# A change to a kernel

A Trainium2 kernel in raw Bass. Each change is traced through the code before it is run; then its result is given, and at the end why.

## The inputs

From the reference program:

~~~python
D_MODEL = 1024
BATCH = 1
SEQ = 128
DEPTH = 2
DEC_BATCH = 1
DEC_SEQ = 512
PAST_LEN = 128
GRID_W = 64
D_MIX = D_MODEL
D_ATTN = D_MIX // 2
D_CONV = D_MIX - D_ATTN
N_HEADS = 4
HEAD_DIM = D_ATTN // (2 * N_HEADS)
V_DIM = 2 * HEAD_DIM
CONV_W = 3
D_FF = 2816
ROPE_BASE = 10000.0
EPS = 1e-6
Q_BLOCK = 128
N_MOD = 6
D_IN = 3 * D_ATTN + 3 * D_CONV
SPLITS = (D_ATTN, 2 * D_ATTN, 3 * D_ATTN, 3 * D_ATTN + D_CONV, 3 * D_ATTN + 2 * D_CONV)
kernel_name = 'hybrid_diffattn_shortconv_dit_step'
_drawn_inputs = setup_inputs
def setup_inputs(seed: int = 0) -> dict:
    key = jax.random.key(seed)
    ks = jax.random.split(key, 24)
    f32 = jnp.float32
    nrm = lambda k, shape, s: jax.random.normal(k, shape, f32) * s
    return {
        'x_prompt': nrm(ks[0], (BATCH, SEQ, D_MODEL), 1.0),
        'x_sample': nrm(ks[1], (DEC_BATCH, DEC_SEQ, D_MODEL), 1.0),
        'cache_k': nrm(ks[2], (DEC_BATCH, DEPTH, PAST_LEN, N_HEADS, 2, HEAD_DIM), 1.0),
        'cache_v': nrm(ks[3], (DEC_BATCH, DEPTH, PAST_LEN, N_HEADS, V_DIM), 1.0),
        'c': nrm(ks[4], (DEC_BATCH, D_MODEL), 1.0),
        'c_ctx': nrm(ks[5], (D_MODEL,), 1.0),
        'w_mod': nrm(ks[6], (DEPTH, D_MODEL, N_MOD * D_MODEL), D_MODEL ** -0.5),
        'b_mod': nrm(ks[7], (DEPTH, N_MOD * D_MODEL), 0.02),
        'norm1_g': 1.0 + nrm(ks[8], (DEPTH, D_MODEL), 0.02),
        'w_in': nrm(ks[9], (DEPTH, D_MODEL, D_IN), D_MODEL ** -0.5),
        'q_norm_g': 1.0 + nrm(ks[10], (DEPTH, HEAD_DIM), 0.02),
        'k_norm_g': 1.0 + nrm(ks[11], (DEPTH, HEAD_DIM), 0.02),
        'lambda_q1': nrm(ks[12], (DEPTH, HEAD_DIM), 0.1),
        'lambda_k1': nrm(ks[13], (DEPTH, HEAD_DIM), 0.1),
        'lambda_q2': nrm(ks[14], (DEPTH, HEAD_DIM), 0.1),
        'lambda_k2': nrm(ks[15], (DEPTH, HEAD_DIM), 0.1),
        'subln_g': 1.0 + nrm(ks[16], (DEPTH, V_DIM), 0.02),
        'conv_w': nrm(ks[17], (DEPTH, CONV_W, D_CONV), CONV_W ** -0.5),
        'conv_norm_g': 1.0 + nrm(ks[18], (DEPTH, D_CONV), 0.02),
        'w_out': nrm(ks[19], (DEPTH, D_MIX, D_MODEL), D_MIX ** -0.5),
        'norm2_g': 1.0 + nrm(ks[20], (DEPTH, D_MODEL), 0.02),
        'w_up': nrm(ks[21], (DEPTH, D_MODEL, 2 * D_FF), D_MODEL ** -0.5),
        'ffn_conv_w': nrm(ks[22], (DEPTH, CONV_W, 2 * D_FF), CONV_W ** -0.5),
        'w_down': nrm(ks[23], (DEPTH, D_FF, D_MODEL), D_FF ** -0.5),
    }
def setup_inputs(seed=0):
    import zlib
    import numpy as np
    out = dict(_drawn_inputs(seed))
    spreads = {}
    factors = {'norm1_g': 2.932,
     'q_norm_g': 8.0,
     'lambda_q1': 3.171,
     'lambda_q2': 4.166,
     'lambda_k2': 5.615,
     'subln_g': 6.35,
     'conv_norm_g': 5.401,
     'norm2_g': 3.163}
    for name, (base, spread) in spreads.items():
        noise = np.random.default_rng([zlib.crc32(name.encode()), seed]).standard_normal(out[name].shape)
        drawn = base * np.exp(spread * noise) if base else spread * noise
        out[name] = __import__('jax').numpy.asarray(drawn.astype(out[name].dtype))
    for name, factor in factors.items():
        out[name] = (out[name] * factor).astype(out[name].dtype)
    return out
~~~

## The kernel

This version passes the check below. Parts that the changes do not touch are left out, as marked.

~~~python
import math
from contextlib import ExitStack
import concourse.bass as bass
import numpy as np
from concourse import mybir
F32 = mybir.dt.float32
F32R = mybir.dt.float32r
ALU = mybir.AluOpType
ACT = mybir.ActivationFunctionType
AX = mybir.AxisListType
ds = bass.ds
P = 128
D = 1024
KT = D // P
DEPTH = 2
SEQ, DEC, PAST = 128, 512, 128
NH, HD, VD = 4, 64, 128
D_ATTN = D_CONV = 512
FF = 2816
NMOD = 6
GRID_W = 64
EPS = 1e-6
SCALE = HD ** -0.5
T = 644
HALF = T // 2
C_PROMPT, C_SAMPLE = 1, 130
TOK_TILES = [C_PROMPT] + [C_SAMPLE + P * i for i in range(DEC // P)]
NT = len(TOK_TILES)
PIECES = [(C_PROMPT, SEQ, 0, C_PROMPT, 0), (C_SAMPLE, HALF - C_SAMPLE, 0, C_SAMPLE, 1),
          (HALF, C_SAMPLE + DEC - HALF, 1, 0, 1)]
TILE_CUTS = [(t, max(c0, h * HALF) - c0, min(c0 + P, (h + 1) * HALF) - max(c0, h * HALF), h, max(c0 - h * HALF, 0))
             for t, c0 in enumerate(TOK_TILES) for h in range(2) if max(c0, h * HALF) < min(c0 + P, (h + 1) * HALF)]
B_RMS = [(5, 6), (5, 6), (3, 4)]
B_SUM, C_SUM = 6, 400
N_KEY = PAST + DEC
TILE_SEQ = [0] + [1] * (DEC // P)
K_PROMPT, K_PAST, K_SAMPLE = 0, SEQ, SEQ + PAST
UC = 256
SLOT = KT * UC
QC, KH = 512, KT // 2
C_U, O_U, G_U = 6, 12, 16
N_SPLIT = 18
SPLIT_SLOT = N_SPLIT // 2
# ... lines 44 to 51 stand in the diff
BLK = KH * P
DW = 2 * P
MOD_PRE = 8
MOD_LAYER = 24
RAW_SLOT = N_SPLIT // 2
RAW_PRE = 0
MOD_PRE_G, MOD_LAYER_G = MOD_PRE // 2, MOD_LAYER // 2
NORM1, MIXN = 2 * KT, 2 * 4
NORMED = NORM1 + MIXN
LAG = 3
QUAD = 32
LAST = DEPTH - 1
POOL_FULL = 2
GAP_A = [10] * LAST + [6]
def load_order(l):
    order = []
    for n in range(2, N_SPLIT):
        if l == LAST and n == O_U + 2:
            order.append(("gap", 0))
        order.append(("split", n))
        if 3 <= n < 7:
            order.append(("pair", n - 1))
        elif l < LAST and n >= O_U + 2:
            order.append(("pair", n - O_U + 4))
    if l < LAST:
        order.append(("gap", 0))
    return order
ORDER = [load_order(l) for l in range(DEPTH)]
def pair_home(l, h):
    if h == GAP_A[l] + 1:
        return "x"
    return "t" if h >= 6 and h % 2 == 0 else "p"
def pair_landed(l, h):
    homes = [(i, j) for i in range(DEPTH) for j in range(2, GAP_A[i] + 2) if pair_home(i, j) == pair_home(l, h)]
    return 32 * (homes.index((l, h)) + 1)
B11, B12, B21, B22, T1, T2, T3 = range(7)
T4 = B12
BANKS = [(0, 1, 2), (3, 4, 5)]
B_GATE = [[(0, 1), (5, 6)], [(2, 3), (4, 7)]]
def chunk_of(g):
    return max(c for c in range(len(CHUNKS)) if CH0[c] <= g)
def s_gates(c):
    return [g for g in range(CH0[c], CH0[c] + CHUNKS[c]) if g not in CLASSIC]
def bank_set(g):
    step = sum(len(s_gates(c)) - 1 for c in range(chunk_of(g)))
    return (step + g - s_gates(chunk_of(g))[0]) % 2
def down_banks(c, m):
    last = bank_set(s_gates(c)[-1])
    other = BANKS[1 - last][0:2]
    return [other, (2, 5), BANKS[last][0:2]][m % 3]
def a22_block(g):
    return 7 - (g - s_gates(chunk_of(g))[0]) % 2
def s1_block(g):
    return (8, 1)[(g - s_gates(chunk_of(g))[0]) % 2]
S_GATES = [g for g in range(N_GATE) if g not in CLASSIC]
def su(l, g):
    return S_LAYER * l + S_GATES.index(g)
def loaded(l, g, b):
    if b >= 6 or b == 1:
        return 16 * (sum(b in (a22_block(j), s1_block(j)) for j in S_GATES) * l
                     + sum(b in (a22_block(j), s1_block(j)) for j in S_GATES if j <= g))
    return 16 * (su(l, g) + 1)
def summed(l, g):
    return 16 * (su(l, g) + 1)
def dm(l, c, m):
    return 8 * (len(CHUNKS) * l + c) + m
def dq(l, c, q):
    return 2 * (len(CHUNKS) * l + c) + q // 2
V_BMOD, V_N1, V_N2, V_CONV, V_CNG, V_SUB, V_FFN = 0, 48, 56, 64, 76, 80, 128
V_FT = 2 * FF // P
V_N = V_FFN + 3 * V_FT
ROUNDS = NH * NT
HALVES = 24
N_SMALL = 8
N_ROWS = 10
YT_BANKS = [6, 7, 0, 1, 3, 4, 2, 5, 6, 7]
YT_EARLY = 3
YT_WAITS = {0: 4, 2: 6, 4: 7, NT: KT}
OT_BANKS = [2, 3, 4, 0, 1]
MOD_BANK = 7
PRE_SLOT = {0: 0, 4: 2, 1: 1, 5: 3, 2: 4, 6: 5, 3: 6, 7: 7}
def mod_bank(l, h):
    return 2 if l is not None and h == GAP_A[l] + 1 else MOD_BANK
def sum_bank(l, h):
    return 4 if l and h == 1 else mod_bank(l, h)
LAM_INIT = [0.8 - 0.6 * math.exp(-0.3 * i) for i in range(DEPTH)]
def hybrid_step(nc, x_prompt, x_sample, cache_k, cache_v, c_sample, c_ctx, w_mod, b_mod, norm1_g, w_in, q_norm_g,
                k_norm_g, lambda_q1, lambda_k1, lambda_q2, lambda_k2, subln_g, conv_w, conv_norm_g, w_out,
                norm2_g, w_up, ffn_conv_w, w_down, ident_in, rope_in, y_prompt, y_sample, new_k, new_v):
    ctx = ExitStack()
    with ctx:
        def sb(name, shape, dt=F32, scope=None):
            return (scope or ctx).enter_context(nc.sbuf_tensor(name, shape, dt))
        def sem(name):
            return ctx.enter_context(nc.semaphore(name))
        x = sb("x", [P, KT, T])
        raw_all = sb("raw_all", [P, 9 * BLK])
        early = ExitStack()
        pre_w = sb("pre_w", [P, MOD_PRE // 2, SLOT], scope=early)
        early.close()
        w_hi = sb("w_hi", [P, 2, SLOT], F32R)
        w_lo = sb("w_lo", [P, 2, SLOT], F32R)
        rms5 = sb("rms5", [P, NT])
        rms5b = sb("rms5b", [P, NT])
        ssq = sb("ssq", [P, T])
        sq = sb("sq", [P, T])
        diag = sq
        tmp = sb("tmp", [P, 2, T])
        ident = sb("ident", [P, P])
        ones = sb("ones", [P, P])
        junk = sb("junk", [P, VD])
        rope = sb("rope", [P, 2, 4, HD])
        vecs = sb("vecs", [P, DEPTH, V_N])
        modv = sb("modv", [P, NMOD, KT, 2])
        gain = sb("gain", [P, KT, 2])
        cT = sb("cT", [P, KT, QUAD])
        mod_row = sb("mod_row", [P, 2 * UC])
        qkg = sb("qkg", [P, 2, DEPTH, HD])
        neglam = sb("neglam", [P, DEPTH])
        lam_s = sb("lam_s", [P, 4])
        eps = sb("eps", [P, 1])
        st8 = sb("st8", [P, 2, 8])
        mx = sb("mx", [P, 2, 2])
        nbias = sb("nbias", [P, 2, 2])
        sums = sb("sums", [P, 2, 2])
        rec = sb("rec", [P, 2, 2])
        ssq_o = sb("ssq_o", [P, ROUNDS])
        vrow = sb("vrow", [P, DEPTH, 3, P], scope=early)
        crow = sb("crow", [P, P], scope=early)
        brow = sb("brow", [1, 768], scope=early)
        lamb = sb("lamb", [P, 4, DEPTH, HD], scope=early)
        lamp = sb("lamp", [P, 2, DEPTH, HD], scope=early)
        xsq = sb("xsq", [P, NT, D], scope=early)
        early.close()
        mix = ExitStack()
        h_hi = sb("h_hi", [P, KT, T], F32R, scope=mix)
        h_lo = sb("h_lo", [P, KT, T], F32R, scope=mix)
        first = ExitStack()
        mod_q = sb("mod_q", [P, 4, SLOT], scope=first)
        first.close()
        aT = sb("aT", [P, N_KEY], scope=mix)
        rope_q = sb("rope_q", [P, 2, 2, 4, HD], scope=mix)
        qT = sb("qT", [P, NH, NT * P], scope=mix)
        kT = sb("kT", [P, NH, K_SAMPLE + DEC], scope=mix)
        v = sb("v", [P, 6, D_ATTN], scope=mix)
        pair = ExitStack()
        mod_p = sb("mod_p", [P, 2, SLOT], scope=pair)
        pair.close()
        cgb = sb("cgb", [P, 2, T], scope=mix)
        tap = tmp
        y = sb("y", [P, 4, T], scope=mix)
        sb("pair_rest", [P, 2 * SLOT - 6 * T], scope=mix)
        norm = ExitStack()
        hn = sb("hn", [P, 4, T], scope=norm)
        norm.close()
        prep = ExitStack()
        qraw = sb("qraw", [P, 2, D_ATTN], scope=prep)
        qn = sb("qn", [P, NT, D_ATTN], scope=prep)
        rt = sb("rt", [P, 2, D_ATTN], scope=prep)
        kc = sb("kc", [P, D_ATTN], scope=prep)
        prep.close()
        stage = ExitStack()
        xin = sb("xin", [P, NT, D], scope=stage)
        stage.close()
        att = ExitStack()
        probs = sb("probs", [P, 2, 2, N_KEY], scope=att)
        o = sb("o", [P, ROUNDS, VD], scope=att)
        att.close()
        mix.close()
        last_out = ExitStack()
        yo = sb("yo", [P, NT, D], scope=last_out)
        last_out.close()
        mlp = ExitStack()
        hc_hi = sb("hc_hi", [P, KH, 4, HALF], F32R, scope=mlp)
        hc_lo = sb("hc_lo", [P, KH, 4, HALF], F32R, scope=mlp)
        early_gap = ExitStack()
        mod_t = sb("mod_t", [P, 2, SLOT], scope=early_gap)
        early_gap.close()
        ht_hi = sb("ht_hi", [P, KH, 3, HALF], F32R, scope=mlp)
        ht_lo = sb("ht_lo", [P, KH, 3, HALF], F32R, scope=mlp)
        gap = ExitStack()
        mod_x = sb("mod_x", [P, 2, SLOT], scope=gap)
        gap.close()
        ub = sb("ub", [P, 2, T], scope=mlp)
        cen = tmp
        gt = sb("gt", [P, T], scope=mlp)
        s1 = sb("s1", [P, HALF], scope=mlp)
        u2 = sb("u2", [P, HALF], scope=mlp)
        p5 = sb("p5", [P, HALF], scope=mlp)
        ub_held = sb("ub_held", [P, 2, T], scope=mlp)
        plain = ExitStack()
# ... lines 243 to 249 stand in the diff
        probsT = ps[:, 5:7, :].rearrange("p b n -> p (b n)")
        tmp_h = tmp[:, :, :].rearrange("p a (b n) -> p (a b) n", n=HALF)
        xf = x[:, :, :].rearrange("p t n -> p (t n)")
        raw = raw_all[:, 0:2 * SLOT].rearrange("p (b n) -> p b n", b=2)
        raw_f = raw_all[:, :]
        raw_b = raw_all[:, :].rearrange("p (b n) -> p b n", n=BLK)
        whi_f, wlo_f = (t[:, :, :].rearrange("p b n -> p (b n)") for t in (w_hi, w_lo))
        whi_b, wlo_b = (t.rearrange("p (b n) -> p b n", n=BLK) for t in (whi_f, wlo_f))
        hb_hi, hb_lo = (t[:, :, :, :].rearrange("p k s n -> p k (s n)") for t in (hc_hi, hc_lo))
        hfv = hfull[:, :, :].rearrange("p k (h n) -> p k h n", h=2)
        mf = modv[:, :, :, :].rearrange("p v t s -> p (v t s)")
        raw_full = [sem("raw_full0"), sem("raw_full1")]
        pre_full = [sem("pre_full%d" % u) for u in range(MOD_PRE)]
        hi_done = [sem("hi_done0"), sem("hi_done1")]
        split_full = [sem("split_full0"), sem("split_full1")]
        unit_done = [sem("unit_done0"), sem("unit_done1")]
        mod_used = sem("mod_used")
        row_read, modT_full, mod_ready = sem("row_read"), sem("modT_full"), sem("mod_ready")
        c_in, small_in, rows_in, rope_full, xp_in, kv_in, out_done = (
            sem(s) for s in ("c_in", "small_in", "rows_in", "rope_full", "xp_in", "kv_in", "out_done"))
        part_in = [sem("part_in0"), sem("part_in1")]
        part_hi, part_lo = sem("part_hi"), sem("part_lo")
        id_in, rows_copied, halves_ready = sem("id_in"), sem("rows_copied"), sem("halves_ready")
        xs_in = [sem("xs_in0"), sem("xs_in1")]
        bank3_first = sem("bank3_first")
        sq_added, y_out = sem("sq_added"), sem("y_out")
        const_ready, silu_c, setup_full, setup_read = (sem("const_ready"), sem("silu_c"), sem("setup_full"),
                                                       sem("setup_read"))
        lam_ready, lam_exp, cT_ready = sem("lam_ready"), sem("lam_exp"), sem("cT_ready")
        xT_full, xT_read = sem("xT_full"), sem("xT_read")
        x_ready, sq_ready, ssq_ready = sem("x_ready"), sem("sq_ready"), sem("ssq_ready")
        stat_full, rms_ready = sem("stat_full"), sem("rms_ready")
        sum_ready = sem("sum_ready")
        diag_ready, rb_full = sem("diag_ready"), sem("rb_full")
        tmp_ready, hh_ready, h_ready = sem("tmp_ready"), sem("hh_ready"), sem("h_ready")
        qkv_full, qkv_read, qsq_ready, qsum_ready, qrms_ready, qk_ready, qkT_full, qkT_read, v_ready = (
            sem(s) for s in ("qkv_full", "qkv_read", "qsq_ready", "qsum_ready", "qrms_ready", "qk_ready",
                             "qkT_full", "qkT_read", "v_ready"))
        nk_out = sem("nk_out")
        conv_full, cg_read, xb_read = sem("conv_full"), sem("cg_read"), sem("xb_read")
        qk_full, max_ready, exp_done, a_ready, aT_full, aT_ready, pv_full, o_read = (
            sem(s) for s in ("qk_full", "max_ready", "exp_done", "a_ready", "aT_full", "aT_ready", "pv_full",
                             "o_read"))
        orms_ready, on_ready, oT_full, oT_hi, oT_read, mix_ready = (
            sem(s) for s in ("orms_ready", "on_ready", "oT_full", "oT_hi", "oT_read", "mix_ready"))
        out_full = sem("out_full")
        xr_ready, hh2_ready, h2_ready, tsum_ready, thi_ready, t_ready = (
            sem(s) for s in ("xr_ready", "hh2_ready", "h2_ready", "tsum_ready", "thi_ready", "t_ready"))
        modq_full, v_in = [sem("modq_full%d" % u) for u in range(4)], sem("v_in")
        modx_full, modt_full, modp_full = sem("modx_full"), sem("modt_full"), sem("modp_full")
        hf_ready, hp_ready, tap0_ready = sem("hf_ready"), sem("hp_ready"), sem("tap0_ready")
        blk_full = [sem("blk_full%d" % b) for b in range(9)]
        sum_full = {b: sem("sum_full%d" % b) for b in (1, 2, 4)}
        sum5_ready = sem("sum5_ready")
        up_hi = [sem("up_hi%d" % i) for i in range(4)]
        up_lo = [sem("up_lo%d" % i) for i in range(4)]
        dn_full, dn_hi, dn_lo = ([sem("%s%d" % (s, i)) for i in range(2)] for s in ("dn_full", "dn_hi", "dn_lo"))
        prod_done, gate_read = sem("prod_done"), sem("gate_read")
        s1_ready, p5_ready, u2_ready = sem("s1_ready"), sem("p5_ready"), sem("u2_ready")
        c11_ready, c12_ready, c21_ready, c22_ready = (sem(s) for s in ("c11_ready", "c12_ready", "c21_ready",
                                                                       "c22_ready"))
        cen_ready, taps_ready, silu_ready, gm_ready, gh_ready, g_ready = (
            sem(s) for s in ("cen_ready", "taps_ready", "silu_ready", "gm_ready", "gh_ready", "g_ready"))
        dn_done, dn_read = sem("dn_done"), sem("dn_read")
# ... lines 314 to 330 left out
        def _(sp):
# ... lines 332 to 367 left out
            for l in range(DEPTH):
# ... lines 369 to 388 left out
                    return (l, j + 8) if j < 16 else (l + 1, j - 16)
                def mod_pair(h):
                    if h == 6:
                        sp.wait_ge(o_read, ROUNDS * (l + 1))
                    elif h == 7:
                        sp.wait_ge(mix_ready, MIXN * (l + 1))
                    else:
                        free_of_mod(2 * h - (2 if h > 7 else 0))
                    buf, full = (mod_t, modt_full) if pair_home(l, h) == "t" else (mod_p, modp_full)
                    for i in range(2):
                        layer, unit = mod_source(2 * h + i)
                        sp.dma_start(buf[:, i, :].rearrange("p (t n) -> p t n", n=UC),
                                     w_mod_v[:, layer * KT:(layer + 1) * KT, unit * UC:(unit + 1) * UC]
                                     ).then_inc(full, 16)
                def gap_first():
                    sp.wait_ge(o_read, ROUNDS * (l + 1))
                    if l < LAST:
                        free_of_mod(2 * 9)
                    for i in range(2):
                        layer, unit = mod_source(2 * GAP_A[l] + i)
                        sp.dma_start(mod_t[:, i, :].rearrange("p (t n) -> p t n", n=UC),
                                     w_mod_v[:, layer * KT:(layer + 1) * KT, unit * UC:(unit + 1) * UC]
                                     ).then_inc(modt_full, 16)
                def gap_second():
                    sp.wait_ge(mix_ready, MIXN * (l + 1))
                    for i in range(2):
                        layer, unit = mod_source(2 * GAP_A[l] + 2 + i)
                        sp.dma_start(mod_x[:, i, :].rearrange("p (t n) -> p t n", n=UC),
                                     w_mod_v[:, layer * KT:(layer + 1) * KT, unit * UC:(unit + 1) * UC]
                                     ).then_inc(modx_full, 16)
                if l:
                    sp.wait_ge(dn_lo[1], dq(l - 1, len(CHUNKS) - 1, 3) + 1)
                    split_unit(1)
                for kind, n in ORDER[l]:
                    if l == 0 and (kind, n) == ("split", 3):
                        sp.wait_ge(mod_used, 6)
                        first_mods(0, (0, 1))
                    elif l == 0 and (kind, n) == ("pair", 2):
                        sp.wait_ge(mod_used, 8)
                        first_mods(0, (2, 3))
                    if kind == "gap":
                        gap_first()
                    elif kind == "pair":
                        mod_pair(n)
                    else:
                        free_of_split(n - 2)
                        if n < G_U:
                            split_unit(n)
                        else:
                            gate_unit(n % 2, CLASSIC[n - G_U])
                if l < LAST:
                    free_of_mod(2 * 10)
                gap_second()
                def free_of_slot0():
                    free_of_split(G_U)
                def block(b, row, half, g):
                    sp.dma_start(raw_f[:, BLK * b:BLK * (b + 1)].rearrange("p (t n) -> p t n", n=P),
                                 w_up_v[:, l * KT + KH * half:l * KT + KH * (half + 1),
                                        row * FF + g * P:row * FF + (g + 1) * P]).then_inc(blk_full[b], 16)
                def up_blocks(g):
                    n, c = su(l, g), chunk_of(g)
                    i = g - s_gates(c)[0]
                    if i >= 2:
                        sp.wait_ge(up_lo[3], n - 1)
                    elif c == 0:
                        free_of_split(G_U + 1)
                    elif i == 0:
                        sp.wait_ge(up_lo[3], n)
                    block(a22_block(g), 1, 1, g)
                    if i >= 2:
                        sp.wait_ge(up_lo[0], n - 1)
                        sp.wait_ge(sum_full[2], 16 * (n - 1))
                    elif i == 0 and n:
                        sp.wait_ge(up_lo[0], n)
                        sp.wait_ge(sum_full[2], 16 * n)
                    elif c == 0 and i:
                        free_of_slot0()
                    block(s1_block(g), 1, 0, g)
                    if i:
                        sp.wait_ge(up_lo[0], n)
                        sp.wait_ge(sum_full[4], 16 * n)
                    elif c == 0:
                        free_of_slot0()
                    else:
                        sp.wait_ge(dn_lo[0], dq(l, c - 1, 2) + 1)
                    block(0, 0, 0, g)
                    if i:
                        sp.wait_ge(up_lo[1], n)
                        sp.wait_ge(sum5_ready, n)
                    block(2, 0, 0, g)
                    block(3, 0, 1, g)
                    if i:
                        sp.wait_ge(up_lo[2], n)
                    elif c:
                        sp.wait_ge(dn_lo[1], dq(l, c - 1, 3) + 1)
                    block(4, 1, 0, g)
                    block(5, 0, 1, g)
                def down_block(c, q):
                    last = s_gates(c)[-1]
                    if q == 0:
                        sp.wait_ge(up_lo[1], su(l, last) + 1)
                        for b in (2, 4):
                            sp.wait_ge(sum_full[b], summed(l, last))
                        sp.wait_ge(sum5_ready, su(l, last) + 1)
                    elif q == 1:
                        sp.wait_ge(up_lo[3], su(l, last) + 1)
                    else:
                        sp.wait_ge(dn_lo[q % 2], dq(l, c, q - 2) + 1)
                    k0 = l * (FF // P) + CH0[c]
                    sp.dma_start(raw[:, q % 2, 0:CHUNKS[c] * DW].rearrange("p (t n) -> p t n", n=DW),
                                 w_down_v[:, k0:k0 + CHUNKS[c], q * DW:(q + 1) * DW]).then_inc(dn_full[q % 2], 16)
                for c in range(len(CHUNKS)):
                    for g in s_gates(c):
                        up_blocks(g)
                    for q in range(4):
                        down_block(c, q)
                if l < LAST:
                    sp.wait_ge(dn_lo[0], dq(l, len(CHUNKS) - 1, 2) + 1)
                    load(0, w_in_v, (l + 1) * KT, KH, 0, QC)
                    sp.wait_ge(prod_done, 7 * S_LAYER * (l + 1))
                    sp.wait_ge(taps_ready, 2 * N_GATE * (l + 1))
                    first_mods(l + 1, range(4))
            for j in range(2 * NT):
                kh, t = divmod(j, NT)
                sp.wait_ge(yT_read, j + 1)
                dst = y_prompt[0] if t == 0 else y_sample[0, (t - 1) * P:t * P, :]
                sp.dma_start(dst[:, kh * 512:(kh + 1) * 512], yo[:, t, kh * 512:(kh + 1) * 512]).then_inc(y_out, 16)
            sp.wait_ge(y_out, 16 * 2 * NT)
        @block.gpsimd
        def _(pool):
            ck = cache_k.rearrange("b l p h s d -> p (b l) (h s d)")
            cv = cache_v.rearrange("b l p h e -> p (b l) (h e)")
            nk = new_k.rearrange("b l p h s d -> p (b l) (h s d)")
            nv = new_v.rearrange("b l p h e -> p (b l) (h e)")
            pool.wait_ge(const_ready, 2)
# ... lines 524 to 587 left out
        def _(pe):
# ... lines 589 to 657 left out
            def turn_out(j):
# ... lines 659 to 663 left out
                for s in range(4):
                    ins = nc.tensor.transpose(ps[:, YT_BANKS[j], s * P:(s + 1) * P],
# ... lines 666 to 716 left out
            for l in range(DEPTH):
# ... lines 718 to 979 left out
                def product(b, part, bank, first):
# ... lines 981 to 990 left out
                    ins.then_inc(prod_done, 1)
# ... lines 992 to 1029 left out
                def down(c, m, k0, k1):
                    kf, b = CHUNKS[c], m // 2 % 2
                    wh, wl = (half[:, b, 0:kf * DW].rearrange("p (t n) -> p t n", n=DW)[
                        :, :, m % 2 * P:(m % 2 + 1) * P] for half in (w_hi, w_lo))
                    for h in range(2):
                        out = ps[:, down_banks(c, m)[h], 0:HALF]
                        for k in range(k0, k1):
                            gh, gl = (gg[:, k, i, h * HALF:(h + 1) * HALF] for i in range(2))
# ... lines 1038 to 1042 left out
                def down_chunk(c):
                    kf, n = CHUNKS[c], su(l, s_gates(c)[-1])
                    pe.wait_ge(dn_lo[0], dq(l, c, 0) + 1)
                    pe.wait_ge(g_ready, N_GATE * l + CH0[c] + kf - 1)
# ... lines 1047 to 1051 left out
                    pe.wait_ge(g_ready, N_GATE * l + CH0[c] + kf)
                    down(c, 0, kf - 1, kf)
                    down(c, 1, kf - 1, kf)
                    for m in range(2, KT):
                        if m % 2 == 0:
                            pe.wait_ge(dn_lo[m // 2 % 2], dq(l, c, m // 2) + 1)
# ... lines 1058 to 1060 left out
                        elif c < len(CHUNKS) - 1:
# ... lines 1062 to 1064 left out
                        if l == LAST and c == len(CHUNKS) - 1 and m == KT - 1:
# ... lines 1066 to 1068 left out
                for c in range(len(CHUNKS)):
# ... lines 1070 to 1075 left out
        def _(act):
# ... lines 1077 to 1119 left out
            def split_hi_of(l, n, i=None, size=SLOT):
# ... lines 1121 to 1123 left out
                if l and n < 2:
                    act.wait_ge(dn_done, dm(l - 1, len(CHUNKS) - 1, 5 + 2 * n) + 1)
# ... lines 1126 to 1138 left out
            for l in range(DEPTH):
# ... lines 1140 to 1279 left out
                def square(k, i=None):
                    act.wait_ge(x_ready, at(16 * l + (KT + k + 1), i, 2))
                    kx = at(k % KT * T, i, 2 * T)
                    A(sq[:, :], xf[:, ds(kx, T)] if i is not None else xf[:, kx:kx + T], ACT.Square
# ... lines 1284 to 1300 left out
                def h_high(k):
# ... lines 1302 to 1304 left out
                    base = k // KH * T
                    A(hb_hi[:, k % KH, base:base + T], hfull[:, k, :], ACT.Copy).then_inc(hh2_ready, 1)
# ... lines 1307 to 1315 left out
                def gate_copy(j):
                    act.wait_ge(unit_done[j], done(l, G_U + j))
                    u = (ub, ub_held)[j]
                    for s in range(2):
                        b0, b1 = B_GATE[j][s]
                        if b1 == b0 + 1:
                            ins = A(u[:, s, :].rearrange("p (h n) -> p h n", h=2), ps[:, b0:b1 + 1, 0:HALF],
                                    ACT.Copy)
                        else:
                            A(u[:, s, 0:HALF], ps[:, b0, 0:HALF], ACT.Copy)
                            ins = A(u[:, s, HALF:T], ps[:, b1, 0:HALF], ACT.Copy)
                    ins.then_inc(gate_read, 1)
                def c21(g):
                    n = su(l, g)
                    act.wait_ge(prod_done, 7 * n + 7)
                    act.wait_ge(taps_ready, 2 * (N_GATE * l + g))
                    A(ub[:, 1, 0:HALF], ps[:, BANKS[bank_set(g)][0], 0:HALF], ACT.Copy, scale=-1.0
                      ).then_inc(c21_ready, 1)
                def centre(g, s):
                    if g in CLASSIC:
                        act.wait_ge(gate_read, N_CLASSIC * l + CLASSIC.index(g) + 1)
                    else:
                        act.wait_ge(c12_ready, su(l, g) + 1)
                        if s:
                            act.wait_ge(c21_ready, su(l, g) + 1)
                    act.wait_ge(gm_ready, N_GATE * l + g)
                    w = V_FFN + V_FT + s * (V_FT // 2) + g
                    u = ub_held if g == HELD else ub
                    A(cen[:, s, :], u[:, s, :], ACT.Copy, scale=vecs[:, l, w:w + 1]).then_inc(cen_ready, 1)
                def silu(g):
                    act.wait_ge(taps_ready, 2 * (N_GATE * l + g) + 1)
                    A(cen[:, 0, :], cen[:, 0, :], ACT.Silu).then_inc(silu_ready, 1)
                def gate_hi(g):
                    c = chunk_of(g)
                    act.wait_ge(gm_ready, N_GATE * l + g + 1)
                    if dm(l, c, 0):
                        act.wait_ge(dn_done, dm(l, c, 0))
                    if g == FIRST + 1:
                        act.wait_ge(t_ready, 4 * l + 4)
                    A(gg[:, g - CH0[c], 0, :], gt[:, :], ACT.Copy).then_inc(gh_ready, 1)
                def up_split_hi(g, i):
                    n, c = su(l, g), chunk_of(g)
                    if g == FIRST:
                        act.wait_ge(unit_done[i // 2], done(l, G_U + i // 2))
                    elif g == s_gates(c)[0]:
                        act.wait_ge(dn_done, dm(l, c - 1, 5 + 2 * (i // 2)) + 1)
                    else:
                        act.wait_ge(prod_done, 7 * (n - 1) + (2, 4, 6, 7)[i])
                    if i == 3:
                        b = a22_block(g)
                        act.wait_ge(blk_full[b], loaded(l, g, b))
                        A(whi_f[:, 6 * BLK:7 * BLK], raw_f[:, b * BLK:(b + 1) * BLK], ACT.Copy).then_inc(up_hi[3], 1)
                        return
                    src = raw_b[:, 2 * i:2 * (i + 1), :]
                    if i == 0:
                        act.wait_ge(blk_full[0], loaded(l, g, 0))
                        act.wait_ge(sum_full[1], summed(l, g))
                        src = first_pair(g)
                    elif i == 1:
                        act.wait_ge(sum_full[2], summed(l, g))
                        act.wait_ge(blk_full[3], loaded(l, g, 3))
                    else:
                        act.wait_ge(sum_full[4], summed(l, g))
                        act.wait_ge(sum5_ready, su(l, g) + 1)
                    A(whi_b[:, 2 * i:2 * (i + 1), :], src, ACT.Copy).then_inc(up_hi[i], 1)
# ... lines 1381 to 1387 stand in the diff
                    w = CHUNKS[c] * DW
                    A(w_hi[:, q % 2, 0:w], raw[:, q % 2, 0:w], ACT.Copy).then_inc(dn_hi[q % 2], 1)
                def snapshot(g, dst, bank, product, read, ready):
                    n = su(l, g)
                    act.wait_ge(prod_done, 7 * n + product)
                    act.wait_ge(read, n)
                    A(dst[:, :], ps[:, bank, 0:HALF], ACT.Copy).then_inc(ready, 1)
                combo_hi(T1, 0, 0, 1)
                up_split_hi(FIRST, 0)
                gate_copy(0)
                combo_hi(T2, 1, 1, 3)
                up_split_hi(FIRST, 1)
                combo_hi(T3, 0, 1, 2)
                centre(0, 0)
                centre(0, 1)
                gate_copy(1)
                for c in range(len(CHUNKS)):
                    for g in s_gates(c):
                        bx, by, bz = BANKS[bank_set(g)]
                        prev = g - 1 if g > CH0[c] else None
                        nxt = g + 1 if g + 1 < CH0[c] + CHUNKS[c] else None
                        if g == s_gates(c)[0]:
                            up_split_hi(g, 2)
                        elif prev is not None:
                            c21(prev)
                            centre(prev, 1)
                        snapshot(g, s1, bx, 1, c11_ready, s1_ready)
                        if g == FIRST:
                            combo_hi(T4, 1, 0, 4)
                        up_split_hi(g, 3)
                        snapshot(g, p5, by, 2, c22_ready, p5_ready)
                        if g == FIRST:
                            snapshot(g, u2, bx, 3, c12_ready, u2_ready)
                        if prev is not None and prev != HELD:
                            silu(prev)
                        if nxt is not None:
                            up_split_hi(nxt, 0)
                        if g != FIRST:
                            snapshot(g, u2, bx, 3, c12_ready, u2_ready)
                        if prev is not None:
                            gate_hi(prev)
                        if nxt is not None:
                            up_split_hi(nxt, 1)
                            up_split_hi(nxt, 2)
                        else:
                            down_split_hi(c, 0)
                        centre(g, 0)
                    last = CH0[c] + CHUNKS[c] - 1
                    c21(last)
                    centre(last, 1)
                    down_split_hi(c, 1)
                    silu(last)
                    gate_hi(last)
                    if last + 1 == HELD:
                        centre(HELD, 0)
                        centre(HELD, 1)
                    down_split_hi(c, 2)
                    if last + 1 == HELD:
                        silu(HELD)
                    if c < len(CHUNKS) - 1:
                        down_split_hi(c, 3)
                        up_split_hi(s_gates(c + 1)[0], 0)
                        up_split_hi(s_gates(c + 1)[0], 1)
                    elif l < LAST:
# ... lines 1452 to 1462 left out
            for j in range(2 * NT):
                act.wait_ge(yT_full, j + 1)
                kh, t = divmod(j, NT)
                A(yo[:, t, kh * 512:(kh + 1) * 512], ps[:, YT_BANKS[j], :], ACT.Copy).then_inc(yT_read, 1)
        @block.vector
        def _(dve):
# ... lines 1469 to 1507 left out
            for a, e in ((0, 1), (C_SAMPLE - 1, C_SAMPLE), (T - 2, T)):
# ... lines 1509 to 1560 left out
            for l in range(DEPTH):
# ... lines 1562 to 1635 left out
                def clear_pads():
                    for buf in (h_hi, h_lo):
                        for a, e in ((0, 1), (C_SAMPLE - 1, C_SAMPLE), (T - 2, T)):
# ... lines 1639 to 1719 left out
                for i in range(HALVES):
# ... lines 1721 to 1765 left out
                    if kind == 1 and h:
# ... lines 1767 to 1771 left out
                        for j, off in ((0, 0), (2, 2)):
                            dve.drain()
                            V.scalar_tensor_tensor(out=tap[:, tile, 1:T - 1], in0=z[:, off:off + T - 2],
                                                   scalar=cw(j), in1=tap[:, tile, 1:T - 1], op0=ALU.mult, op1=ALU.add)
# ... lines 1776 to 1818 left out
                def add_to_x(banks, vec, k, i, signal):
                    for c0, n, h, p0, s in PIECES:
                        g0 = (vec * KT + k) * 2 + s
                        gate = mf[:, g0:g0 + 1] if i is None else mf[:, ds(i * 4 + g0, 1)]
                        a = k * T + c0
                        xs = xf[:, a:a + n] if i is None else xf[:, ds(i * (2 * T) + a, n)]
# ... lines 1825 to 1857 left out
                for i in range(KT + 2):
# ... lines 1859 to 1866 left out
                    if i >= 2:
                        k = i - 2
                        base = k // KH * T
                        dve.wait_ge(hh2_ready, KT * l + k + 1)
                        V.tensor_tensor(hb_lo[:, k % KH, base:base + T], hfull[:, k, :],
                                        hb_hi[:, k % KH, base:base + T].bitcast(F32), ALU.subtract
# ... lines 1873 to 1879 left out
                def taps(g, s, j):
                    w = V_FFN + j * V_FT + s * (V_FT // 2) + g
                    u = ub_held if g == HELD else ub
                    return V.scalar_tensor_tensor(out=cen[:, s, 1:T - 1], in0=u[:, s, j:j + T - 2],
                                                  scalar=vecs[:, l, w:w + 1], in1=cen[:, s, 1:T - 1], op0=ALU.mult,
# ... lines 1885 to 1898 left out
                def gate_lo(g):
                    c = chunk_of(g)
                    dve.wait_ge(gh_ready, N_GATE * l + g + 1)
                    V.tensor_tensor(gg[:, g - CH0[c], 1, :], gt[:, :], gg[:, g - CH0[c], 0, :].bitcast(F32),
# ... lines 1903 to 1913 left out
                def down_split_lo(c, q):
                    dve.wait_ge(dn_hi[q % 2], dq(l, c, q) + 1)
                    w = CHUNKS[c] * DW
                    V.tensor_tensor(w_lo[:, q % 2, 0:w], raw[:, q % 2, 0:w], w_hi[:, q % 2, 0:w].bitcast(F32),
                                    ALU.subtract).then_inc(dn_lo[q % 2], 1)
                def c11(g):
                    n = su(l, g)
                    dve.wait_ge(prod_done, 7 * n + 4)
# ... lines 1922 to 1924 left out
                def c22(g):
                    n = su(l, g)
                    dve.wait_ge(prod_done, 7 * n + 5)
                    dve.wait_ge(p5_ready, n + 1)
                    V.scalar_tensor_tensor(out=ub[:, 1, HALF:T], in0=ps[:, BANKS[bank_set(g)][0], 0:HALF],
                                           scalar=-1.0, in1=p5[:, :], op0=ALU.mult, op1=ALU.subtract
                                           ).then_inc(c22_ready, 1)
                def c12(g):
                    n = su(l, g)
                    dve.wait_ge(prod_done, 7 * n + 6)
                    dve.wait_ge(u2_ready, n + 1)
                    V.tensor_tensor(ub[:, 0, HALF:T], ps[:, BANKS[bank_set(g)][1], 0:HALF], u2[:, :], ALU.add
                                    ).then_inc(c12_ready, 1)
                def down_add(c, m):
                    dve.wait_ge(dn_done, dm(l, c, m) + 1)
                    add_to_x(down_banks(c, m), 5, m, None, x_ready if c == len(CHUNKS) - 1 else dn_read)
# ... lines 1941 to 1955 left out
                for c in range(len(CHUNKS)):
                    for g in s_gates(c):
                        prev = g - 1 if g > CH0[c] else None
                        nxt = g + 1 if g + 1 < CH0[c] + CHUNKS[c] else None
# ... lines 1960 to 1982 left out
                            c22(g)
                        if nxt is not None:
                            up_split_lo(nxt, 1)
                            c12(g)
                            up_split_lo(nxt, 2)
                        else:
                            down_split_lo(c, 0)
                            c12(g)
                    last = CH0[c] + CHUNKS[c] - 1
                    first_taps(last)
                    last_taps(last)
                    gate_mult(last)
                    gate_lo(last)
                    down_split_lo(c, 1)
                    final = c == len(CHUNKS) - 1
                    if final and l < LAST:
                        V.memset(ssq[:, :], 0.0)
                    def square_sum(m):
                        if final and l < LAST:
                            add_square(KT + m, None, m == KT - 2)
                    down_add(c, 0)
                    if last + 1 == HELD:
                        first_taps(HELD)
                        last_taps(HELD)
                    down_split_lo(c, 2)
                    square_sum(0)
                    down_add(c, 1)
                    square_sum(1)
                    down_add(c, 2)
                    if last + 1 == HELD:
                        gate_mult(HELD)
                    down_split_lo(c, 3)
                    square_sum(2)
                    down_add(c, 3)
                    square_sum(3)
                    down_add(c, 4)
                    square_sum(4)
                    if not final:
                        up_split_lo(s_gates(c + 1)[0], 0)
                    down_add(c, 5)
                    if final and l < LAST:
                        split_lo_of(l + 1, 0)
                    square_sum(5)
                    if not final:
                        up_split_lo(s_gates(c + 1)[0], 1)
                        continue
                    down_add(c, 6)
                    square_sum(6)
                    down_add(c, 7)
def _tables():
    half = HD // 2
    nf = HD // 4
    inv = (10000.0 ** (-np.arange(nf, dtype=np.float32) / nf)).astype(np.float32)
    tok = np.arange(DEC)
    ang = np.concatenate([np.tile(pos.astype(np.float32)[:, None] * inv[None], (1, 2))
                          for pos in (tok // GRID_W, tok % GRID_W)], axis=1)
    sign = np.tile(np.repeat(np.float32([-1, 1]), nf), 2)
    both = np.stack([np.cos(ang), np.sin(ang) * sign]).astype(np.float32)
    assert both.shape == (2, DEC, 2 * half)
    return {"ident": np.eye(P, dtype=np.float32),
            "rope": np.ascontiguousarray(both.reshape(2, DEC // P, P, HD).transpose(2, 0, 1, 3))}
_INS = ['x_prompt', 'x_sample', 'cache_k', 'cache_v', 'c', 'c_ctx', 'w_mod', 'b_mod', 'norm1_g', 'w_in', 'q_norm_g',
        'k_norm_g', 'lambda_q1', 'lambda_k1', 'lambda_q2', 'lambda_k2', 'subln_g', 'conv_w', 'conv_norm_g', 'w_out',
        'norm2_g', 'w_up', 'ffn_conv_w', 'w_down']
_OUTS = [(1, SEQ, D), (1, DEC, D), (1, DEPTH, SEQ, NH, 2, HD), (1, DEPTH, SEQ, NH, VD)]
# ... lines 2048 to 2054 stand in the diff
        a = np.ascontiguousarray(inputs[name] if name in inputs else tables[name])
        arrays[f"in_{name}_dram"] = a
        args.append(nc.dram_tensor(f"in_{name}_dram", a.shape, mybir.dt.from_np(a.dtype), kind="ExternalInput").ap())
    for i, shape in enumerate(_OUTS):
        args.append(nc.dram_tensor(f"out_{i}_dram", shape, F32, kind="ExternalOutput").ap())
    hybrid_step(nc, *args)
    r = _run(nc, [arrays], core_ids=[0])
    return tuple(r.results[0][f"out_{i}_dram"] for i in range(len(_OUTS)))
~~~

## The check

Each version is built for the chip and then run in the instruction-level simulator with its race detector on. The run must end, and the outputs must be finite and agree with the reference within bounds. A version can fail by a data race, a semaphore race, a deadlock, NaN or inf, wrong values, a read of memory that it has not written, or a refusal by the build. The simulator fills memory that was never written with NaN and refuses most reads of bytes that still belong to an earlier tile.

## Change 1, to the kernel above

~~~diff
--- before.py
+++ after.py
@@ -44,8 +44,8 @@
 N_GATE = FF // P
 CLASSIC = [0, 6]
 N_CLASSIC = len(CLASSIC)
-CHUNKS = [6, 6, 5, 5]
-CH0 = [0, 6, 12, 17]
+CHUNKS = [6, 8, 8]
+CH0 = [0, 6, 14]
 S_LAYER = N_GATE - N_CLASSIC
 FIRST = 1
 HELD = CLASSIC[1]
@@ -243,7 +243,7 @@
         g_early = sb("g_early", [P, 2, 2, T], scope=plain)
         hfull = sb("hfull", [P, KT, T], scope=plain)
         plain.close()
-        gg = sb("gg", [P, CHUNKS[0], 2, T], F32R, scope=mlp)
+        gg = sb("gg", [P, max(CHUNKS), 2, T], F32R, scope=mlp)
         mlp.close()
         ps = ctx.enter_context(nc.psum_tensor("ps", [P, 8, 512], F32))
         scores = ps[:, 2:5, :].rearrange("p b n -> p (b n)")
@@ -1381,7 +1381,7 @@
                 def down_split_hi(c, q):
                     n = su(l, s_gates(c)[-1])
                     if q < 2:
-                        act.wait_ge(prod_done, 7 * n + (3, 7)[q])
+                        act.wait_ge(prod_done, 7 * n + (4, 7)[q])
                     else:
                         act.wait_ge(dn_done, dm(l, c, 2 * q - 3) + 1)
                     act.wait_ge(dn_full[q % 2], 16 * (dq(l, c, q) + 1))
@@ -2048,7 +2048,8 @@
 def kernel(**inputs):
     import concourse.bacc as _bacc
     from concourse.bass_utils import run_bass_kernel_spmd as _run
-    nc = _bacc.Bacc("TRN2", target_bir_lowering=False, num_devices=1)
+    nc = _bacc.Bacc("TRN2", target_bir_lowering=False, num_devices=1,
+                     dynamic_dma_scratch_size=2048)
     tables = _tables()
     arrays, args = {}, []
     for name in _INS + ["ident", "rope"]:
~~~

### Trace

1. Hunks.
 - `CHUNKS`, `CH0` become `[6, 8, 8]`, `[0, 6, 14]`. This alters `s_gates`, `bank_set`, `down_banks`, `a22_block`, `s1_block`, `dm`, `dq`, and the width `CHUNKS[c]*DW` in `raw`, `w_hi` and `w_lo`.
 - `gg` gets `max(CHUNKS)` = 8 slots.
 - `down_split_hi` at q = 0 waits for product 4 instead of 3.
 - `dynamic_dma_scratch_size=2048` goes to the builder.

2. Tables. 6+8+8 = 22 = `N_GATE`. With `CLASSIC = [0, 6]`, `s_gates` gives 1..5, 7..13 and 14..21, and 5+7+8 = 20 = `S_LAYER`. `su(0,13)` = 11, `su(0,14)` = 12. HELD = 6 still starts chunk 1, so `last + 1 == HELD` holds after chunk 0.

3. Space. `gg` grows by 2·2·644·4 = 10304 bytes per partition. The Trainium skill gives a 16 KiB descriptor scratch. At 2048 it releases 14336 bytes, more than the growth. Whether the smaller ring suffices for the Pool queue's DMAs rests on lines left out.

4. Do the wider down weights fit? `BLK` = 512 and `SLOT` = 2048. Eight tiles of `DW` = 256 make 2048, exactly one slot. A six-tile chunk filled 1536 words: blocks 0-2 in slot 0 and blocks 4-6 in slot 1. An eight-tile chunk fills 0-3 and 4-7, so blocks 3 and 7 are the new bytes.

5. Block 3, the `w_hi` side: is it still being read when q = 0 overwrites it? `up_split_hi` frees pair i after products `(2, 4, 6, 7)[i]`, and pair 1 is blocks 2 and 3. The new wait for 4 covers both. Slot 1 waits for 7. `w_lo` follows through `dn_hi`. Could the later wait cause a stall? Before it, ACT has already issued `snapshot(g, u2, ...)`, and product 4 needs nothing that `down_split_hi` makes, so no cycle shows.

6. Block 3, the `raw` side: `down_block` q = 0 waits `up_lo[1]` at `su(l, last) + 1`, plus the sums and `sum5_ready`. `up_lo[1]` is the split of blocks 2 and 3. For the next chunk, blocks 2 and 3 are issued behind `sp.wait_ge(dn_lo[0], dq(l, c - 1, 2) + 1)`, after the last reader of slot 0. That side closes.

7. Block 7 on the way in: q = 1 waits `up_lo[3]` at `su(l, last) + 1`, so both a22 blocks are used up. At the end of chunk 1 that is 12.

8. Block 7 on the way out: what holds the next chunk's load off it? In layer 0, SP ends chunk 1 with `down_block(1, 3)`, which waits only for `dn_lo[1]` of q = 1, then writes `raw[:, 1, 0:2048]`, blocks 4 to 7. Next comes `up_blocks(14)`: n = 12, c = 2, i = 0. The branch is `elif i == 0: sp.wait_ge(up_lo[3], n)`, i.e. 12, which q = 1 already needed. `a22_block(14)` = 7, so `block(7, 1, 1, 14)` starts at once.
 The waits on `dn_lo[0]` and `dn_lo[1]` for q = 2 and q = 3 come only afterwards, before blocks 0 and 4. Nothing orders the two DMAs into block 7. The Trainium skill's page on DMA says two DMAs on one queue are not ordered and only the completion semaphore orders them. ACT's `down_split_hi(1, 3)` and DVE's `down_split_lo` also read block 7 while it may be rewritten: words 1536 to 2047, tiles 6 and 7 of the down weights. In the six-tile form block 7 lay outside the down slot, which is why no wait stood there.
 At the chunk 0 to 1 boundary `CHUNKS[0]` = 6 leaves block 7 free, so the first collision is chunk 1 to 2.

9. Banks. `bank_set` of the last gates: g = 5 gives 0, g = 13 gives 4+6 = 10, so 0; g = 21 gives 10+7 = 17, so 1. The last chunk's `down_banks` therefore flips: m = 6 now sits in (0, 1) rather than (3, 4). `YT_BANKS[2]` = 0 with `YT_WAITS[2]` = 6 suggests turn j = 2 may enter bank 0 while m = 6 is still unread. The `turn_out` waits are left out, so this remains a second suspicion, later in the run.

10. Weighing. Certain on every schedule: the unordered writes and reads of `raw` block 7 at the chunk 1 to 2 boundary of layer 0, met first. Values could also spoil, but the race detector should report the overlap first. A build refusal over scratch size is possible but unsupported by printed lines. The forecast is a data race on `raw_all`.

Verdict before the run: it fails with a data race (chance of passing: 4 in 100).

### Result

The version failed with a data race.

~~~text
RaceCondition: Single-core race (core 0)
WRITE(raw_all) without proper synchronization with prior op WRITE(raw_all) that updates dn_full1 to 64, but this WRITE only waited on dn_full1 >= 48. Both are SDMA packets (numbered per (queue, engine) ring, over the whole run, in the order their producers registered them): prior is packets on HWDGE queue of SP (qSPDynamicHW) engines 0,1,2,3,4,5,6,7,8,9,10,11,12,13,14,15 (#171 on engine 0); current is packets on HWDGE queue of SP (qSPDynamicHW) engines 0,1,2,3,4,5,6,7,8,9,10,11,12,13,14,15 (#172 on engine 0): same ring (engine 0), but no packet from #171 up to (not including) #172 carries DMB  [cut]
Prior Instruction I-350 :  SP DMACopy wait:S[dn_lo1]>=3 out=[dt.float32@raw_all_set+2048:[[4608, 128], [256, 8], [1, 256]]] in=[dt.float32@in_w_down_dram_set+787200:[[1024, 128], [131072, 8], [1, 256]]] queue=qSPDynamicHW mode=Copy oob_is_err=True cce_op=AluOpType.bypass single_packet=False ant_dge_precooked=True  update:S[dn_full1]+=16
Current Instruction I-352 :  SP DMACopy wait:S[up_lo3]>=12 out=[dt.float32@raw_all_set+3584:[[4608, 128], [128, 4], [1, 128]]] in=[dt.float32@in_w_up_dram_set+2888192:[[5632, 128], [720896, 4], [1, 128]]] queue=qSPDynamicHW mode=Copy oob_is_err=True cce_op=AluOpType.bypass single_packet=False ant_dge_precooked=True  update:S[blk_full7]+=16
~~~

## Trying a fix

Step 8 found it. I-350 is `down_block(1, 3)`, held by `dn_lo1` >= 3; I-352 is `block(7, 1, 1, 14)`, held only by `up_lo3` >= 12. Block 7 needs `dn_lo1` >= 4. The patch also mends step 9's bank flip, whose `turn_out` waits are likely those of `YT_WAITS`.

~~~diff
--- before.py
+++ after.py
@@ -125,5 +125,5 @@
 N_SMALL = 8
 N_ROWS = 10
-YT_BANKS = [6, 7, 0, 1, 3, 4, 2, 5, 6, 7]
+YT_BANKS = [6, 7, 3, 4, 0, 1, 2, 5, 6, 7]
 YT_EARLY = 3
 YT_WAITS = {0: 4, 2: 6, 4: 7, NT: KT}
@@ -455,4 +455,5 @@
                     elif i == 0:
                         sp.wait_ge(up_lo[3], n)
+                        sp.wait_ge(dn_lo[1], dq(l, c - 1, 3) + 1)
                     block(a22_block(g), 1, 1, g)
                     if i >= 2:
~~~

`dn_lo[1]` at q = 3 follows the landing and both reads of slot 1, so block 7 is then free. SP already waited for it before block 4, and that split needs none of gate 14's loads: no cycle shows. With the swapped `YT_BANKS`, turns 2 and 3 follow m = 5, turns 4 and 5 follow m = 6. Left-out layer-start code that assumes the old bank parity, and the smaller ring, remain the risks. Chance of passing: 80 in 100.

The patched version passed the check.

The run confirms that both hunks together pass the check; it was not run on a chip. The wait cures the `raw_all` race. At c = 1 it adds more order than needed: `CHUNKS[0]` = 6 leaves block 7 free, so loading blocks 7 and 8 early beside the end of chunk 0's down split is given up. At c = 2 block 8, which lies outside both down slots, is held back as well, because its load is issued after block 7's. The `YT_BANKS` hunk guessed at left-out `turn_out` waits, and no run tested it alone.

## Why change 1 failed

The deciding rule is the Trainium skill's, in its DMA page: a shared queue does not make a later DMA's write wait for an earlier DMA's write, and a wait on the earlier DMA's completion semaphore is what orders them. Even within one ring a write is not ordered after an earlier write.

Before the change a down slot held at most `6 * DW` = 1536 words, so slot 1 ended at word 3583 and block 7 lay outside it. After the change an eight-tile chunk fills slot 1 to word 4095, so gate 14's load of block 7 writes the same words as `down_block(1, 3)`. A chip could therefore leave wrong bytes in the down weights or in gate 14's block (not run).

The trace in hindsight. The forecast was right. Step 8 decided it, and the message shows the pair and the wait that it named.

Step 9's second fault is likely real. With `bank_set(21)` = 1, m = 6 uses banks (0, 1), while `YT_BANKS[2]` = 0 goes with `YT_WAITS[2]` = 6. In the patched version banks 3 and 4 come at j = 2 and 3, and banks 0 and 1 from j = 4, where `YT_WAITS[4]` = 7. The step rested on left-out `turn_out` lines, and no run shows the collision. Step 3's doubt about the smaller ring is settled for this check: the patched version keeps `dynamic_dma_scratch_size=2048`. Step 10's possible build refusal did not come either, since the failing version reached the simulator.

To carry over. When chunks grow so that a shared staging slot is filled to its end, list the blocks that become newly covered and check that each later load into them waits for the slot's last reader, not merely for the block's own previous use.
